# A change to a kernel

A Trainium2 kernel in raw Bass. Each change is traced through the code before it is run; then its result is given, and at the end why.

## The inputs

From the reference program:

~~~python
D_MODEL = 1024
BATCH = 1
SEQ = 512
DEPTH = 2
GRID_W = 64
CTX_LEN = 256
HEAD_DIM = 64
A_HEADS = 8
A_KV_HEADS = 2
C_HEADS = 8
C_KV_HEADS = 2
WINDOW = 128
BLOCK = 128
BRANCH_WIDTH = A_HEADS * HEAD_DIM
B_WIDTH = BRANCH_WIDTH
CONV_W = 3
N_BRANCH = 3
N_MOD = 6
ROPE_THETA = 10000.0
PEER_HEADS = 8
N_KEYS = 128
N_EXPERTS = N_KEYS * N_KEYS
PEER_TOPK = 16
PEER_QDIM = 256
PEER_BLOCK = 128
IN_COLS = (A_HEADS + 2 * A_KV_HEADS + C_HEADS + 2 * C_KV_HEADS) * HEAD_DIM + 3 * B_WIDTH + N_BRANCH * D_MODEL
DEEPNORM_ALPHA = (2 * DEPTH) ** 0.25
DEEPNORM_BETA = (8 * DEPTH) ** -0.25
LN_EPS = 1e-6
RMS_EPS = 1e-6
NEG_INF = -1e30
ATTN_SCALE = HEAD_DIM ** -0.5
kernel_name = 'hybrid_dit_gqa_conv_swa_peer'
_drawn_inputs = setup_inputs
def setup_inputs(seed: int = 0) -> dict:
    key = jax.random.key(seed)
    ks = jax.random.split(key, 21)
    L = DEPTH
    D = D_MODEL
    def nrm(k, shape, scale):
        return jax.random.normal(k, shape, jnp.float32) * scale
    return {
        'x': nrm(ks[0], (BATCH, SEQ, D), 1.0),
        'c': nrm(ks[1], (BATCH, D), 1.0),
        'ctx': nrm(ks[2], (BATCH, CTX_LEN, D), 1.0),
        'c_ctx': nrm(ks[3], (D,), 1.0),
        'w_mod': nrm(ks[4], (L, D, N_MOD * D), 0.5 * D ** -0.5),
        'b_mod': nrm(ks[5], (L, N_MOD * D), 0.02),
        'w_in': nrm(ks[6], (L, D, IN_COLS), D ** -0.5),
        'q_norm': 1.0 + nrm(ks[7], (L, HEAD_DIM), 0.02),
        'k_norm': 1.0 + nrm(ks[8], (L, HEAD_DIM), 0.02),
        'conv_w': nrm(ks[9], (L, CONV_W, B_WIDTH), CONV_W ** -0.5),
        'sink': nrm(ks[10], (L, C_HEADS), 0.5),
        'w_branch': nrm(ks[11], (L, N_BRANCH, BRANCH_WIDTH, D), DEEPNORM_BETA * BRANCH_WIDTH ** -0.5),
        'w_out': nrm(ks[12], (L, D, D), DEEPNORM_BETA * D ** -0.5),
        'ln1_g': 1.0 + nrm(ks[13], (L, D), 0.02),
        'ln1_b': nrm(ks[14], (L, D), 0.02),
        'w_pq': nrm(ks[15], (L, D, PEER_HEADS * PEER_QDIM), D ** -0.5),
        'sub_keys': nrm(ks[16], (L, PEER_HEADS, 2, N_KEYS, PEER_QDIM // 2), (PEER_QDIM // 2) ** -0.5),
        'u_tab': nrm(ks[17], (L, N_EXPERTS, D), D ** -0.5),
        'v_tab': nrm(ks[18], (L, N_EXPERTS, D), DEEPNORM_BETA * PEER_HEADS ** -0.5),
        'ln2_g': 1.0 + nrm(ks[19], (L, D), 0.02),
        'ln2_b': nrm(ks[20], (L, D), 0.02),
    }
def setup_inputs(seed=0):
    import zlib
    import numpy as np
    out = dict(_drawn_inputs(seed))
    spreads = {}
    factors = {'ctx': 8.0, 'c_ctx': 7.128, 'b_mod': 7.952, 'q_norm': 8.0, 'k_norm': 8.0, 'sink': 64.0}
    for name, (base, spread) in spreads.items():
        noise = np.random.default_rng([zlib.crc32(name.encode()), seed]).standard_normal(out[name].shape)
        drawn = base * np.exp(spread * noise) if base else spread * noise
        out[name] = __import__('jax').numpy.asarray(drawn.astype(out[name].dtype))
    for name, factor in factors.items():
        out[name] = (out[name] * factor).astype(out[name].dtype)
    return out
~~~

## The kernel

This version passes the check below. Parts that the changes do not touch are left out, as marked.

~~~python
from contextlib import ExitStack, contextmanager
import concourse.bass as bass
from concourse import mybir
P = 128
D = 1024
KD = D // P
LAYERS = 2
LAT, CTX = 4, 2
TILES = LAT + CTX
TOK = TILES * P
HD = 64
HEADS = 8
KV = 2
BW = HEADS * HD
BC = BW // P
QKV = 3 * BW
SCALE = HD ** -0.5
ALPHA = (2 * LAYERS) ** 0.25
# ... lines 19 to 24 stand in the diff
EXPERTS = NK * NK
UR, VR = 4, 8
GR = 4
GROUPS = TOPK // GR
# ... lines 29 to 33 left out
ds = bass.ds
class Chain:
# ... lines 36 to 40 left out
    def wait(self, alone=None):
        self.eng.wait_ge(self.sem, self.base + self.k)
        if alone is not None:
            self.eng.sem_inc(alone, 1)
    @contextmanager
    def loop(self, start, n, per):
        base, k = self.base, self.k
        with self.eng.Fori(start, start + n) as r:
            self.base, self.k = base + k + (r - start) * per, 0
            yield r
            assert self.k == per, ("increments of a round", self.k, "not", per)
        self.base, self.k = base, k + n * per
def hybrid_dit_peer(nc, x, ctx, cc, w_mod, b_mod, w_qkv, q_norm, k_norm, conv_w, sink, w_conv, w_gb,
                    w_out, ln1_g, ln1_b, w_pq, sub_keys, u_tab, v_tab, ln2_g, ln2_b, rope_c, rope_s,
                    out):
    with ExitStack() as stack:
        def sb(name, shape, dt=F32):
            return stack.enter_context(nc.sbuf_tensor(name, shape, dt))
        def sem(name):
            return stack.enter_context(nc.semaphore(name))
        x_all = sb("x_all", [P, TILES, D])
        ident = sb("ident", [P, P])
        zeros = sb("zeros", [P, P])
# ... lines 64 to 66 left out
        mask = sb("mask", [P, LAT, 2, P])
# ... lines 68 to 74 left out
        csilu = sb("csilu", [P, KD, 2])
# ... lines 76 to 86 left out
        arena = sb("arena", [P, AK * 256])
        def region(kb, *shape):
            n = 1
            for s in shape:
                n *= s
            a0 = int(kb * 256)
            assert a0 + n <= AK * 256, (kb, shape)
            v = arena[:, a0:a0 + n]
            if len(shape) == 2:
                return v.rearrange("p (a b) -> p a b", b=shape[1])
            if len(shape) == 3:
                return v.rearrange("p (a b c) -> p a b c", b=shape[1], c=shape[2])
            return v
        xT = region(0, KD, TOK)
        wqkv = region(24, KD, QKV)
# ... lines 102 to 113 left out
        rt = region(147, BW)
# ... lines 115 to 123 stand in the diff
        ysb = [region(92 + 2 * b, BW) for b in range(2)]
# ... lines 125 to 132 left out
        mT = region(96, KD, TOK)
        wout = region(120, KD, D)
# ... lines 135 to 148 stand in the diff
        sc = region(158, 2, P)
        sc2 = region(159, 2, P)
        cand = region(160, TOPK, TOPK)
        cand2 = region(161, TOPK, TOPK)
# ... lines 153 to 171 left out
        ps = stack.enter_context(nc.psum_tensor("ps", [P, 8 * BW], F32))
        def bank(b, lo=0, hi=BW):
            return ps[:, b * BW + lo:b * BW + hi]
        mods = nc.dram_tensor("mods", [LAYERS, 2, 6 * D], F32).ap()
        SH1, SC1, G1, SH2, SC2, G2 = range(6)
# ... lines 177 to 207 left out
        def give_credits(eng, who):
            for n in OWNER[who].split():
                if CREDIT[n]:
                    eng.sem_inc(s[n], CREDIT[n])
        def need(eng, name, n):
            eng.wait_ge(s[name], n + CREDIT.get(name, 0))
# ... lines 214 to 216 left out
        live = [TILES, LAT]
        block = stack.enter_context(nc.Block())
        @block.sync
        def _(sp):
# ... lines 221 to 250 stand in the diff
                        sp.dma_start(dst, src).then_inc(s["small_in"], 16)
# ... lines 252 to 258 stand in the diff
                        sp.wait_ge(s["cv_used"], 3 * BC * l + e - 3)
# ... lines 260 to 267 left out
                for j, src in enumerate((mod_row(l, 0, G1), mod_row(l, 1, G1), row_of(ln1_g[l:l + 1]), row_of(ln1_b[l:l + 1]))):
# ... lines 269 to 296 stand in the diff
            need(sp, "x_new", n_tiles[1] + LAT)
            sp.dma_start(out[0, (LAT - 1) * P:LAT * P, :], x_all[:, LAT - 1, :]).then_inc(s["x_out"], 16)
            sp.wait_ge(s["x_out"], 16 * LAT)
        @block.gpsimd
        def _(pool):
# ... lines 302 to 305 left out
            nc.gpsimd.memset(zeros[:], 0.0).then_inc(s["consts_made"], 1)
            nc.gpsimd.iota(iota16[:], [[1, TOPK]], base=0, channel_multiplier=0,
                           allow_small_or_imprecise_dtypes=True).then_inc(s["consts_made"], 1)
            nc.gpsimd.memset(mask[:], 0.0).then_inc(s["consts_made"], 1)
# ... lines 310 to 322 left out
            def head(i, i_idx, b):
                need(pool, "idx_done", i + 1)
                nc.gpsimd.tensor_copy(ist[b][:], idx[:, ds(i_idx * TOPK, TOPK)]).then_inc(s["idx_staged"], 1)
                pool.wait_ge(s["idx_staged"], i + 1)
                for q in range(GROUPS):
                    g = GROUPS * i + q
                    need(pool, "dots_done", UR * g)
                    pool.sem_inc(s["pool_turn"], 1)
                    for k in range(GR):
                        nc.gpsimd.indirect_dma_start(
                            ur[:, k, :], None, u_rows,
                            bass.IndirectOffsetOnAxis(ap=ist[b][:, q * GR + k:q * GR + k + 1], axis=0)
                        ).then_inc(u_in[k], 16)
                    need(pool, "v_used", g - 1)
                    pool.sem_inc(s["pool_turn"], 1)
                    for k in range(GR):
                        nc.gpsimd.indirect_dma_start(
                            vr[:, GR * (q % 2) + k, :], None, v_rows,
                            bass.IndirectOffsetOnAxis(ap=ist[b][:, q * GR + k:q * GR + k + 1], axis=0)
                        ).then_inc(v_in[GR * (q % 2) + k], 16)
# ... lines 343 to 348 left out
        def _(pe):
            give_credits(pe, "pe")
            pe.wait_ge(s["ident_made"], 2)
# ... lines 352 to 367 stand in the diff
                    pe.wait_ge(s["xm_done"], i + 1)
# ... lines 369 to 373 left out
                    pe.wait_ge(s["wqkv_in"], 16 * (l + 1))
# ... lines 375 to 390 left out
            def attend(u, t, branch, lat, yt_before):
                kT, v = (kTa, va) if branch == 0 else (kTc, vc)
                local = lat and branch == 1
                def scores(h):
                    hh = HEADS * u + h
# ... lines 396 to 403 left out
                    else:
                        if lat:
                            mm(bank(o, P, BW), q, kT[:, g, ds(t * P, 3 * P)])
# ... lines 407 to 415 stand in the diff
                    for j in range(first, TILES):
# ... lines 417 to 422 stand in the diff
                        need(pe, "y_done", u)
                    for j in range(first, TILES):
                        if branch == 0:
                            vj = v[:, j, g * HD:(g + 1) * HD]
                        elif j < 4:
                            vj = v[:, ds(t + (j - 1), 1), g * HD:(g + 1) * HD].rearrange("p o d -> p (o d)")
                        else:
                            vj = v[:, j + 2, g * HD:(g + 1) * HD]
# ... lines 431 to 443 stand in the diff
                for k in range(BC):
                    m = nc.tensor.transpose(bank(7, k * P, (k + 1) * P), ysb[branch][:, k * P:(k + 1) * P], ident[:])
# ... lines 446 to 460 left out
            def convolution(l):
                for c in range(BC):
                    if c or l:
                        need(pe, "cv_done", BC * l + c)
                    for j, name in enumerate(("xb_mm", "gc_mm", "gb_mm")):
# ... lines 466 to 470 left out
                        pe.sem_inc(s["cv_used"], 1)
            def merge(l):
                need(pe, "cv_done", BC * (l + 1))
                pe.wait_ge(s["yb_done"], BC * (l + 1))
                with pe.Fori(0, 4) as r:
                    for e6 in range(6):
# ... lines 477 to 480 left out
                        over_tokens(l, 4 * b, lambda k: gbw[b][:, k, :], xT, KD).then_inc(s["g_mm"], 1)
                        over_tokens(l, 4 * b + 2, lambda k: gbw[b][:, KD + k, :], yT[i], BC).then_inc(s["b_mm"], 1)
            def project_out(l):
                pe.wait_ge(s["mT_done"], 24 * (l + 1))
                pe.wait_ge(s["wout_in"], 16 * (l + 1))
                for t in range(live[l]):
                    need(pe, "y_read", n_tiles[l] + t - 1)
# ... lines 488 to 492 left out
            def turn_h(n):
                need(pe, "hn_done", n + 1)
                need(pe, "hT_done", n)
# ... lines 496 to 502 stand in the diff
                    for k in range(GR):
                        slot = GR * (q % 2) + k
                        pe.wait_ge(v_in[slot], 16 * (2 * i + q // 2 + 1))
                        pe.wait_ge(s["diag_done"], GR * g + k + 1)
                        mm(bank(0), dg[:, slot, :], vr[:, slot, 0:BW], False, True)
# ... lines 508 to 529 stand in the diff
                        m = mm(bank(7, k * P, (k + 1) * P), qT_sb[:, k, :],
# ... lines 531 to 560 stand in the diff
                    project(l, 0, LAT, True)
                    project(l, LAT, CTX, False)
# ... lines 563 to 568 left out
        def _(act):
            give_credits(act, "act")
            def copy(o, i, name):
                nc.scalar.copy(o, i).then_inc(s[name], 1)
# ... lines 573 to 602 left out
            def attend(u, t, branch, lat, l, yt_before):
                first = 0 if lat and branch == 0 else 1 if lat else 4
# ... lines 605 to 611 left out
                def evacuate(h):
                    hh = HEADS * u + h
# ... lines 614 to 650 left out
            def std(n):
                act.wait_ge(s["var_done"], n + 1)
                nc.scalar.activation(sd[:, 1:2], sd[:, 0:1], ACT.Sqrt).then_inc(s["std_done"], 1)
            def copy_hT(n):
# ... lines 655 to 661 stand in the diff
                    need(act, "dots_done", GR * (g + 1))
# ... lines 663 to 669 left out
                                             scale=coef[:, q % 2, k:k + 1]).then_inc(s["diag_done"], 1)
# ... lines 671 to 693 stand in the diff
                if route:
# ... lines 695 to 702 stand in the diff
                n0 = n_tiles[l]
# ... lines 704 to 714 stand in the diff
                    project(l, 0, TILES, True)
# ... lines 716 to 725 left out
        def _(dve):
            v = nc.vector
            give_credits(dve, "dve")
            ch = Chain(dve, s["v_chain"])
# ... lines 730 to 744 stand in the diff
                c = ropec[:, ds(t, 1), :].to_broadcast([P, n, HD])
# ... lines 746 to 755 left out
            def norm(q, n, at, g):
# ... lines 757 to 767 left out
            def project(l, lo, n, with_q, per):
                with ch.loop(lo, n, per) as t:
                    i = TILES * l + t
                    need(dve, "xt_mm", i)
                    xt = x_all[:, ds(t, 1), :].rearrange("p o d -> p (o d)")
# ... lines 773 to 884 left out
            def convolution(l):
# ... lines 886 to 889 left out
                for c in range(BC):
# ... lines 891 to 905 left out
                    v.tensor_tensor(yT[1][:, c, 0:w], ycv[:, 0:w], ps[:, 4 * BW:4 * BW + w], ALU.mult).then_inc(s["cv_done"], 1)
                    need(dve, "cv_done", BC * l + c + 1)
                    dve.sem_inc(s["yb_done"], 1)
            def merge(l, per):
                w = width[l]
                with ch.loop(0, 4, per) as r:
                    for e6 in range(6):
# ... lines 913 to 918 left out
                        if i == 0:
                            v.tensor_tensor(o, sg[b][:, 0:w], branch, ALU.mult).then_inc(s["m_evac"], 1)
                            need(dve, "m_evac", e + 1)
                            dve.sem_inc(s["mT_done"], 1)
                        else:
                            v.tensor_tensor(mtmp[:, 0:w], sg[b][:, 0:w], branch, ALU.mult).then_inc(s["m_evac"], 1)
# ... lines 925 to 933 stand in the diff
                    ch.inc(v.bn_stats(stats[:, half, :], xt[:, half * BW:(half + 1) * BW]))
                ch.wait(s["v_turn"])
# ... lines 936 to 941 stand in the diff
                ch.inc(v.tensor_scalar(xt, xt, mv[:, 0:1], rstd[:, 15:16], ALU.subtract, ALU.mult))
# ... lines 943 to 950 stand in the diff
                with ch.loop(0, live[l] // 2, per) as r:
# ... lines 952 to 972 stand in the diff
                    g = GROUPS * i + q
                    for k in range(GR):
                        dve.wait_ge(u_in[k], 16 * (g + 1))
                        v.tensor_tensor_reduce(ur[:, k, :], ur[:, k, :], h_cur, 1.0, 0.0, ALU.mult, ALU.add,
                                               dots[:, q % 2, k:k + 1]).then_inc(s["dots_done"], 1)
                def coefficients(q):
                    g = GROUPS * i + q
                    dve.wait_ge(s["gelu_done"], g + 1)
# ... lines 981 to 993 stand in the diff
                    ch.inc(v.max(v16[:, p, 0:8], sc[:, p, :]))
                ch.wait(s["v_turn"])
# ... lines 996 to 1009 stand in the diff
                ch.inc(v.tensor_tensor(cand, first, second, ALU.add))
                ch.wait(s["v_turn"])
                flat = cand.rearrange("p a b -> p (a b)")
                flat2 = cand2.rearrange("p a b -> p (a b)")
                ch.inc(v.max(top[:, 0:8], flat))
                ch.inc(v.tensor_copy(i16f[:], i16[:]))
                ch.wait(s["v_turn"])
# ... lines 1017 to 1019 left out
                ch.wait(s["v_turn"])
# ... lines 1021 to 1032 stand in the diff
                ch.wait()
# ... lines 1034 to 1046 left out
                ch.wait()
# ... lines 1048 to 1086 stand in the diff
                if l == 0:
# ... lines 1088 to 1093 stand in the diff
                else:
# ... lines 1095 to 1116 left out
def kernel(x, c, ctx, c_ctx, w_mod, b_mod, w_in, q_norm, k_norm, conv_w, sink, w_branch, w_out, ln1_g, ln1_b,
# ... lines 1118 to 1124 left out
    L = LAYERS
    w_in = np.asarray(w_in)
# ... lines 1127 to 1133 stand in the diff
    cv = w_in[..., QKV:QKV + 3 * BW].reshape(L, KD, P, 3, BC, P)[:, :, :, [0, 2, 1]]
    a["w_conv"] = cv.transpose(0, 4, 3, 2, 1, 5).reshape(L, 3 * BC, P, KD, P)
    gate = w_in[..., QKV + 3 * BW:].reshape(L, KD, P, 3, KD, P).transpose(0, 4, 3, 2, 1, 5)
# ... lines 1137 to 1152 left out
~~~

## The check

Each version is built for the chip and then run in the instruction-level simulator with its race detector on. The run must end, and the outputs must be finite and agree with the reference within bounds. A version can fail by a data race, a semaphore race, a deadlock, NaN or inf, wrong values, a read of memory that it has not written, or a refusal by the build. The simulator fills memory that was never written with NaN and refuses most reads of bytes that still belong to an earlier tile.

## Change 1, to the kernel above

~~~diff
--- before.py
+++ after.py
@@ -19,6 +19,8 @@
 EPS = 1e-6
 NEG = -1e30
 LOWEST = -3.4e38
+MB = 384
+MODS = 6 * D // MB
 PH = 8
 TOPK = 16
 NK = 128
@@ -115,9 +117,9 @@
         rq_a = region(149, BW)
         rq_c = region(151, BW)
         rk = region(153, BW)
-        wmod = [region(96 + 16 * b, KD, BW) for b in range(2)]
-        modrow = region(141, 2, BW)[0:2]
-        brow = region(145, 2, BW)[0:2]
+        wmod = [region(12 * b, KD, MB) for b in range(2)]
+        modrow = region(158, 2, MB)[0:2]
+        brow = region(161, 2, MB)[0:2]
         qz = [region(72 + 4 * b, HEADS, P) for b in range(2)]
         pr = [region(80 + 3 * b, TILES * P) for b in range(2)]
         pts = [region(86 + 3 * b, TILES, P) for b in range(2)]
@@ -135,14 +137,14 @@
         rows2 = region(154, 4, D)
         lt = region(72, D)
         wpq = region(0, KD, 2 * PH * P)
-        ur = region(64, UR, D)
-        vr = region(80, VR, D)
-        prow = region(112, 3, D)
-        ln2 = region(124, 2, D)
-        keys = region(132, 2 * PH, P)
-        hn = region(140, D)
-        hT = region(144, KD, P)
-        fx = region(148, D)
+        keys = region(64, 2 * PH, P)
+        fx = region(72, D)
+        prow = region(76, 3, D)
+        ln2 = region(88, 2, D)
+        ur = region(96, UR, D)
+        vr = region(112, VR, D)
+        hn = region(144, D)
+        hT = region(148, KD, P)
         dg = region(152, VR, P)
         q_sb = region(156, 2, P)
         qT_sb = region(157, 2, P)
@@ -221,30 +223,40 @@
             sp.dma_start(ccol[:], cc).then_inc(s["c_in"], 16)
             give_credits(sp, "sp")
             def modulation(l):
-                with sp.Fori(0, 6) as r:
+                def load(e, b):
+                    need(sp, "mod_mm", MODS * l + e - 1)
+                    need(sp, "mod_done", MODS * l + e - 1)
+                    sp.dma_start(wmod[b], w_mod[l, ds(e, 1)].rearrange("o p k n -> p (o k) n")
+                                 ).then_inc(s[f"wmod_in{b}"], 16)
+                    sp.dma_start(brow[:, b, :], b_mod[l:l + 1, ds(e * MB, MB)].partition_broadcast(2)[:, 0, :]
+                                 ).then_inc(s[f"bmod_in{b}"], 16)
+                def store(e, b):
+                    need(sp, "mod_done", MODS * l + e + 1)
+                    sp.dma_start(mods[l, :, ds(e * MB, MB)], modrow[:, b, :]).then_inc(s[f"mod_out{b}"], 16)
+                for b in range(2):
+                    load(b, b)
+                with sp.Fori(1, MODS // 2) as r:
                     for b in range(2):
-                        need(sp, "mod_mm", 12 * l + 2 * r + b - 1)
-                        need(sp, "mod_done", 12 * l + 2 * r + b - 1)
-                        sp.dma_start(wmod[b], w_mod[l, ds(2 * r + b, 1)].rearrange("o p k n -> p (o k) n")
-                                     ).then_inc(s[f"wmod_in{b}"], 16)
-                        sp.dma_start(brow[:, b, :], b_mod[l:l + 1, ds((2 * r + b) * BW, BW)].partition_broadcast(2)
-                                     ).then_inc(s[f"bmod_in{b}"], 16)
-                        if b == 1:
-                            for c in range(2):
-                                need(sp, "mod_done", 12 * l + 2 * r + c + 1)
-                                sp.dma_start(mods[l, :, ds((2 * r + c) * BW, BW)], modrow[:, c, :]
-                                             ).then_inc(s[f"mod_out{c}"], 16)
+                        load(2 * r + b, b)
+                        store(2 * r + (b - 2), b)
                 for b in range(2):
-                    need(sp, f"mod_out{b}", 16 * 6 * (l + 1))
+                    store(MODS - 2 + b, b)
+                for b in range(2):
+                    need(sp, f"mod_out{b}", 8 * MODS * (l + 1))
+            def mod_rows(l):
                 for kind in range(2):
                     for j, which in enumerate((SC1, SH1)):
                         sp.dma_start(rows1[:, 2 * kind + j, :], mod_row(l, kind, which)[:, 0, :]
                                      ).then_inc(s["rows1_in"], 16)
             def mixer(l):
                 if l == 1:
+                    need(sp, "sc_mm", PH * TILES)
+                    need(sp, "gate_done", PH * TILES)
+                    modulation(l)
+                    sp.dma_start(wqkv, w_qkv[l]).then_inc(s["wqkv_in"], 16)
                     need(sp, "x_new", TILES)
-                sp.dma_start(wqkv, w_qkv[l]).then_inc(s["wqkv_in"], 16)
-                if l == 0:
+                    mod_rows(l)
+                else:
                     sp.dma_start(x_all[:, 0:LAT, :], x.rearrange("o (t p) d -> p (o t) d", p=P)).then_inc(s["x_in"], 16)
                     sp.dma_start(x_all[:, LAT:TILES, :], ctx.rearrange("o (t p) d -> p (o t) d", p=P)).then_inc(s["x_in"], 16)
                     for dst, src in ((ropec[:], rope_c), (ropes[:], rope_s), (convw[:], conv_w)):
@@ -252,7 +264,9 @@
                     for dst, src in ((qn, q_norm), (kn, k_norm), (sinks, sink)):
                         for ll in range(LAYERS):
                             sp.dma_start(dst[:, ll, :], row_of(src[ll:ll + 1, :])[:, 0, :]).then_inc(s["small_in"], 16)
-                modulation(l)
+                    modulation(l)
+                    mod_rows(l)
+                    sp.dma_start(wqkv, w_qkv[l]).then_inc(s["wqkv_in"], 16)
                 need(sp, "yT_done", n_att[l] + 2 * live[l])
                 for e in range(3 * BC):
                     if e >= 4:
@@ -269,28 +283,36 @@
                     sp.dma_start(rows2[:, j, :], src[:, 0, :]).then_inc(s["rows2_in"], 16)
             def peer(l):
                 n0 = n_tiles[l]
-                sp.wait_ge(s["x_mid"], n0 + live[l])
+                sp.wait_ge(s["mT_done"], 24 * (l + 1))
                 sp.dma_start(prow[:, 0, :], mod_row(l, 0, SC2)[:, 0, :]).then_inc(s["prow_in"], 16)
                 sp.dma_start(prow[:, 1, :], mod_row(l, 0, SH2)[:, 0, :]).then_inc(s["prow_in"], 16)
                 sp.dma_start(wpq, w_pq[l]).then_inc(s["wpq_in"], 16)
                 sp.dma_start(keys, sub_keys[l]).then_inc(s["keys_in"], 16)
                 for j, src in enumerate((ln2_g, ln2_b)):
                     sp.dma_start(ln2[:, j, :], row_of(src[l:l + 1])[:, 0, :]).then_inc(s["ln2_in"], 16)
+                def next_rows(t):
+                    need(sp, "hn_done", n0 + t)
+                    for j, which in enumerate((SC2, SH2)):
+                        sp.dma_start(prow[:, j, :], mods[l, ds(t // LAT, 1), which * D:(which + 1) * D].partition_broadcast(P)[:, 0, :]
+                                     ).then_inc(s["prow_in"], 16)
                 def g2_row(t):
-                    need(sp, "x_new", n0 + t)
+                    need(sp, "f_read", n0 + t)
                     sp.dma_start(prow[:, 2, :], mods[l, ds(t // LAT, 1), G2 * D:(G2 + 1) * D].partition_broadcast(P)[:, 0, :]
                                  ).then_inc(s["g2_in"], 16)
-                with sp.Fori(0, live[l] - 1) as t:
+                def store(t):
+                    need(sp, "x_new", n0 + t + 1)
+                    sp.dma_start(out[0, ds(t * P, P), :], x_all[:, ds(t, 1), :].rearrange("p o d -> p (o d)")
+                                 ).then_inc(s["x_out"], 16)
+                next_rows(1)
+                g2_row(0)
+                with sp.Fori(1, live[l] - 1) as t:
+                    next_rows(t + 1)
                     g2_row(t)
-                    need(sp, "hn_done", n0 + t + 1)
-                    for j, which in enumerate((SC2, SH2)):
-                        sp.dma_start(prow[:, j, :], mods[l, ds((t + 1) // LAT, 1), which * D:(which + 1) * D].partition_broadcast(P)[:, 0, :]
-                                     ).then_inc(s["prow_in"], 16)
                     if l == 1:
-                        need(sp, "x_new", n0 + t + 1)
-                        sp.dma_start(out[0, ds(t * P, P), :], x_all[:, ds(t, 1), :].rearrange("p o d -> p (o d)")
-                                     ).then_inc(s["x_out"], 16)
+                        store(t - 1)
                 g2_row(live[l] - 1)
+                if l == 1:
+                    store(LAT - 2)
             for l in range(LAYERS):
                 mixer(l)
                 peer(l)
@@ -352,16 +374,17 @@
             pe.wait_ge(s["consts_made"], 3 + 2 * LAT)
             def mm(o, lhsT, rhs, first=True, last=True):
                 return nc.tensor.matmul(o, lhsT, rhs, start=first, stop=last, skip_group_check=True)
+            def mod_block(l, r, b):
+                pe.wait_ge(s[f"wmod_in{b}"], 16 * (MODS // 2 * l + r + 1))
+                need(pe, "mod_done", MODS * l + 2 * r + b - 1)
+                for k in range(KD):
+                    m = mm(bank(6 + b)[0:2, 0:MB], csilu[:, k, :], wmod[b][:, k, :], k == 0, k == KD - 1)
+                m.then_inc(s["mod_mm"], 1)
             def modulation(l):
-                if l == 0:
-                    pe.wait_ge(s["c_silu"], 1)
-                with pe.Fori(0, 6) as r:
+                pe.wait_ge(s["c_silu"], 1)
+                with pe.Fori(0, MODS // 2) as r:
                     for b in range(2):
-                        pe.wait_ge(s[f"wmod_in{b}"], 16 * (6 * l + r + 1))
-                        need(pe, "mod_done", 12 * l + 2 * r + b - 1)
-                        for k in range(KD):
-                            m = mm(bank(b)[0:2, :], csilu[:, k, :], wmod[b][:, k, :], k == 0, k == KD - 1)
-                        m.then_inc(s["mod_mm"], 1)
+                        mod_block(l, r, b)
             def project(l, lo, n, with_q):
                 with pe.Fori(lo, lo + n) as t:
                     i = TILES * l + t
@@ -407,9 +430,8 @@
                         m = mm(bank(o + 1, 0, 2 * P), q, kT[:, g, 6 * P:8 * P])
                     m.then_inc(s["s_mm"], 1)
                 first = 0 if lat and branch == 0 else 1 if lat else 4
-                def values(h):
+                def turn_p(h):
                     hh = HEADS * u + h
-                    g = h // (HEADS // KV)
                     need(pe, "p_done", hh + 1)
                     need(pe, "pta_done", hh)
                     need(pe, "ptb_done", hh)
@@ -417,6 +439,9 @@
                         m = nc.tensor.transpose(bank(4 + j // 4, (j % 4) * P, (j % 4 + 1) * P),
                                                 pr[h % 2][:, j * P:(j + 1) * P], ident[:])
                     m.then_inc(s["pt_mm"], 1)
+                def values(h):
+                    hh = HEADS * u + h
+                    g = h // (HEADS // KV)
                     need(pe, "pta_done", hh + 1)
                     need(pe, "ptb_done", hh + 1)
                     if h == 0:
@@ -431,13 +456,15 @@
                         m = mm(bank(6, h * HD, (h + 1) * HD), pts[h % 2][:, j, :], vj, j == first, j == TILES - 1)
                     m.then_inc(s["pv_mm"], 1)
                 pe.wait_ge(s["qz_done"], u + 1)
-                for h in range(HEADS + 1):
+                for h in range(HEADS + 2):
                     if h < HEADS:
                         scores(h)
                     if h == 2 and yt_before:
                         turn_y(u - 1, 1 - branch)
-                    if h >= 1:
-                        values(h - 1)
+                    if h >= 2:
+                        values(h - 2)
+                    if 1 <= h <= HEADS:
+                        turn_p(h - 1)
             def turn_y(u, branch):
                 need(pe, "y_done", u + 1)
                 need(pe, "yT_done", u)
@@ -496,7 +523,7 @@
                 for k in range(KD):
                     m = nc.tensor.transpose(bank(4, k * P, (k + 1) * P), hn[:, k * P:(k + 1) * P], ident[:])
                 m.then_inc(s["ht_mm"], 1)
-            def head(i, h, gather, route):
+            def head(i, h, gather, route, begins=None, mod=False):
                 j = i + PH if gather else i
                 def sum_group(q):
                     g = GROUPS * i + q
@@ -508,22 +535,18 @@
                         m = mm(bank(1), dg[:, slot, :], vr[:, slot, BW:D], False, True)
                     m.then_inc(s["v_used"], 1)
                 if route:
+                    if begins is not None:
+                        turn_h(begins + 1)
                     need(pe, "hT_done", (j // PH) + 1)
                     need(pe, "q_copied", j)
                     for k in range(KD):
                         m = mm(bank(6, 0, 2 * P), hT[:, k, :], wpq[:, k, ds(h * (2 * P), 2 * P)], k == 0, k == KD - 1)
                     m.then_inc(s["q_mm"], 1)
-                if gather:
-                    sum_group(0)
-                if route:
                     need(pe, "q_copied", j + 1)
                     need(pe, "qT_copied", j)
                     for k in range(2):
                         m = nc.tensor.transpose(bank(6, (2 + k) * P, (3 + k) * P), q_sb[:, k, :], ident[:])
                     m.then_inc(s["qT_mm"], 1)
-                if gather:
-                    sum_group(1)
-                if route:
                     need(pe, "qT_copied", j + 1)
                     need(pe, "sc_copied", j)
                     for k in range(2):
@@ -531,30 +554,39 @@
                                keys[:, ds(2 * h + k, 1), :].rearrange("p o n -> p (o n)"))
                     m.then_inc(s["sc_mm"], 1)
                 if gather:
-                    sum_group(2)
-                    sum_group(3)
-            def heads(n, gather, route):
-                with pe.Fori(0, PH // 2) as r:
+                    if begins is not None:
+                        clear_sum(begins)
+                    for q in range(GROUPS):
+                        sum_group(q)
+                        if mod and q % 2:
+                            mod_block(1, h, q // 2)
+            def heads(n, gather, route, mod=False):
+                first = 0
+                if gather:
+                    first = 1
                     for b in range(2):
-                        head(PH * n + 2 * r + b, 2 * r + b, gather, route)
+                        head(PH * n + b, b, gather, route, n if b == 0 else None, mod)
+                with pe.Fori(first, PH // 2) as r:
+                    for b in range(2):
+                        head(PH * n + 2 * r + b, 2 * r + b, gather, route, None, mod)
             def clear_sum(n):
                 need(pe, "f_read", n)
                 for b in range(2):
-                    mm(bank(b), zeros[:], wpq[:, 0, 0:BW], True, False)
+                    mm(bank(b), zeros[:], vr[:, 0, 0:BW], True, False)
             def peer(l):
                 n0 = n_tiles[l]
                 pe.wait_ge(s["wpq_in"], 16 * (l + 1))
                 pe.wait_ge(s["keys_in"], 16 * (l + 1))
                 turn_h(n0)
                 heads(n0, False, True)
-                with pe.Fori(0, live[l] - 1) as t:
-                    clear_sum(n0 + t)
-                    turn_h(n0 + t + 1)
+                heads(n0, True, True)
+                with pe.Fori(1, live[l] - 1) as t:
                     heads(n0 + t, True, True)
-                clear_sum(n0 + live[l] - 1)
-                heads(n0 + live[l] - 1, True, False)
+                if l == 0:
+                    need(pe, "sc_copied", PH * TILES)
+                heads(n0 + live[l] - 1, True, False, l == 0)
+            modulation(0)
             for l in range(LAYERS):
-                modulation(l)
                 if l == 0:
                     project(l, 0, TILES, True)
                 else:
@@ -655,7 +687,7 @@
                 need(act, "ht_mm", n + 1)
                 need(act, "q_mm", PH * n)
                 copy(hT.rearrange("p a b -> p (a b)"), ps[:, 4 * BW:6 * BW], "hT_done")
-            def head(i, gather, route):
+            def head(i, gather, route, begins=None, norm=None):
                 j = i + PH if gather else i
                 def gelu(q):
                     g = GROUPS * i + q
@@ -671,23 +703,23 @@
                 if gather:
                     gelu(0)
                 if route:
+                    if begins is not None:
+                        copy_hT(begins + 1)
                     need(act, "q_mm", j + 1)
                     copy(q_sb.rearrange("p a b -> p (a b)"), bank(6, 0, 2 * P), "q_copied")
+                    need(act, "qT_mm", j + 1)
+                    need(act, "sc_mm", j)
+                    copy(qT_sb.rearrange("p a b -> p (a b)"), bank(6, 2 * P, 4 * P), "qT_copied")
+                    need(act, "sc_mm", j + 1)
+                    need(act, "top_done", j)
+                    copy(sc.rearrange("p a b -> p (a b)"), bank(7, 0, 2 * P), "sc_copied")
                 if gather:
                     gelu(1)
                     diagonals(0)
-                if route:
-                    need(act, "qT_mm", j + 1)
-                    need(act, "sc_mm", j)
-                    copy(qT_sb.rearrange("p a b -> p (a b)"), bank(6, 2 * P, 4 * P), "qT_copied")
-                if gather:
+                    if norm is not None:
+                        std(norm)
                     gelu(2)
                     diagonals(1)
-                if route:
-                    need(act, "sc_mm", j + 1)
-                    need(act, "gate_done", j)
-                    copy(sc.rearrange("p a b -> p (a b)"), bank(7, 0, 2 * P), "sc_copied")
-                if gather:
                     gelu(3)
                     diagonals(2)
                     diagonals(3)
@@ -695,8 +727,13 @@
                     need(act, "top_done", j + 1)
                     nc.scalar.activation(te[:], top[:], ACT.Exp, bias=ntop[:], accum_out=tsum[:, 0:1]
                                          ).then_inc(s["exp_done"], 1)
-            def heads(n, gather, route):
-                with act.Fori(0, PH // 2) as r:
+            def heads(n, gather, route, norm=None):
+                first = 0
+                if gather:
+                    first = 1
+                    for b in range(2):
+                        head(PH * n + b, gather, route, *((n, norm) if b == 0 else ()))
+                with act.Fori(first, PH // 2) as r:
                     for b in range(2):
                         head(PH * n + 2 * r + b, gather, route)
             def peer(l):
@@ -704,11 +741,10 @@
                 norm0 = 2 * n0 + live[l]
                 copy_hT(n0)
                 heads(n0, False, True)
-                with act.Fori(0, live[l] - 1) as t:
-                    copy_hT(n0 + t + 1)
-                    heads(n0 + t, True, True)
-                    std(norm0 + t)
-                heads(n0 + live[l] - 1, True, False)
+                heads(n0, True, True)
+                with act.Fori(1, live[l] - 1) as t:
+                    heads(n0 + t, True, True, norm0 + t - 1)
+                heads(n0 + live[l] - 1, True, False, norm0 + live[l] - 2)
                 std(norm0 + live[l] - 1)
             for l in range(LAYERS):
                 if l == 0:
@@ -730,15 +766,12 @@
             dve.wait_ge(s["c_sig"], 1)
             dve.wait_ge(s["consts_made"], 3 + 2 * LAT)
             v.tensor_tensor(csilu[:], csig[:], ccol[:], ALU.mult).then_inc(s["c_silu"], 1)
-            def modulation(l):
-                with dve.Fori(0, 6) as r:
-                    for b in range(2):
-                        e = 12 * l + 2 * r + b
-                        need(dve, "mod_mm", e + 1)
-                        dve.wait_ge(s[f"bmod_in{b}"], 16 * (6 * l + r + 1))
-                        need(dve, f"mod_out{b}", 16 * (6 * l + r))
-                        v.tensor_tensor(modrow[:, b, :], bank(b)[0:2, :], brow[:, b, :], ALU.add
-                                        ).then_inc(s["mod_done"], 1)
+            def mod_block(l, r, b):
+                need(dve, "mod_mm", MODS * l + 2 * r + b + 1)
+                dve.wait_ge(s[f"bmod_in{b}"], 16 * (MODS // 2 * l + r + 1))
+                need(dve, f"mod_out{b}", 16 * (MODS // 2 * l + r))
+                v.tensor_tensor(modrow[:, b, :], bank(6 + b)[0:2, 0:MB], brow[:, b, :], ALU.add
+                                ).then_inc(s["mod_done"], 1)
             def rope(o, q, t, n, dup):
                 q4 = q.rearrange("p (h f) -> p h f", f=HD)
                 r4 = rt[:, 0:n * HD].rearrange("p (h f) -> p h f", f=HD)
@@ -925,9 +958,10 @@
                             need(dve, "m_evac", e + 1)
                             v.tensor_tensor(o, o, mtmp[:, 0:w], ALU.add).then_inc(s["mT_done"], 1)
                             dve.wait_ge(s["mT_done"], e + 1)
-            def residual_norm(n, xt, y, gate, gamma, beta, tmp, read, done):
-                v.tensor_tensor(tmp, y, gate, ALU.mult).then_inc(s[read[0]], 1)
-                need(dve, *read)
+            def norm_read(y, gate, tmp, name, count):
+                v.tensor_tensor(tmp, y, gate, ALU.mult).then_inc(s[name], 1)
+                need(dve, name, count)
+            def norm_stats(xt, tmp):
                 ch.inc(v.scalar_tensor_tensor(out=xt, in0=xt, scalar=ALPHA, in1=tmp, op0=ALU.mult, op1=ALU.add))
                 ch.wait(s["v_turn"])
                 for half in range(2):
@@ -936,6 +970,7 @@
                 ch.inc(v.bn_aggr(mv[:], stats[:].rearrange("p a b -> p (a b)")))
                 ch.wait()
                 v.tensor_scalar(sd[:, 0:1], mv[:, 1:2], 1.0, EPS, ALU.mult, ALU.add).then_inc(s["var_done"], 1)
+            def norm_apply(n, xt, gamma, beta, name, count):
                 dve.wait_ge(s["std_done"], n + 1)
                 ch.inc(v.reciprocal(rstd[:, 15:16], sd[:, 1:2]))
                 ch.wait()
@@ -943,8 +978,8 @@
                 ch.wait()
                 ch.inc(v.tensor_tensor(xt, xt, gamma, ALU.mult))
                 ch.wait()
-                v.tensor_tensor(xt, xt, beta, ALU.add).then_inc(s[done[0]], 1)
-                need(dve, *done)
+                v.tensor_tensor(xt, xt, beta, ALU.add).then_inc(s[name], 1)
+                need(dve, name, count)
             def out_norm(l, per):
                 n0 = n_tiles[l]
                 dve.wait_ge(s["rows2_in"], 64 * (l + 1))
@@ -952,21 +987,22 @@
                     for b in range(2):
                         t = 2 * r + b
                         dve.wait_ge(s["y_mm"], n0 + t + 1)
-                        residual_norm(2 * n0 + t, x_all[:, ds(t, 1), :].rearrange("p o d -> p (o d)"),
-                                      ps[:, 2 * b * BW:2 * (b + 1) * BW],
-                                      rows2[:, ds(t // LAT, 1), :].rearrange("p o d -> p (o d)"), rows2[:, 2, :], rows2[:, 3, :],
-                                      lt, ("y_read", n0 + t + 1), ("x_mid", n0 + t + 1))
+                        xt = x_all[:, ds(t, 1), :].rearrange("p o d -> p (o d)")
+                        norm_read(ps[:, 2 * b * BW:2 * (b + 1) * BW],
+                                  rows2[:, ds(t // LAT, 1), :].rearrange("p o d -> p (o d)"), lt, "y_read", n0 + t + 1)
+                        norm_stats(xt, lt)
+                        norm_apply(2 * n0 + t, xt, rows2[:, 2, :], rows2[:, 3, :], "x_mid", n0 + t + 1)
             def next_h(n, t):
                 dve.wait_ge(s["prow_in"], 32 * (n + 1))
                 need(dve, "ht_mm", n)
-                xt = x_all[:, ds(t, 1), :].rearrange("p o d -> p (o d)") if not isinstance(t, int) else x_all[:, t, :]
+                xt = tile_of(t)
                 ch.inc(v.scalar_tensor_tensor(out=hn, in0=prow[:, 0, :], scalar=1.0, in1=xt, op0=ALU.add, op1=ALU.mult))
                 ch.wait()
                 v.tensor_tensor(hn, hn, prow[:, 1, :], ALU.add).then_inc(s["hn_done"], 1)
                 need(dve, "hn_done", n + 1)
                 dve.sem_inc(s["v_turn"], 1)
             h_cur = ps[:, 2 * BW:4 * BW]
-            def head(i, at, gather, route, l):
+            def head(i, at, gather, route, l, begins=None, norm=None, mod=None):
                 j = i + PH if gather else i
                 at_j = at + PH if gather else at
                 def group_dots(q):
@@ -981,13 +1017,38 @@
                     v.tensor_tensor(coef[:, q % 2, :], gl[:, q % 2, :], gates[:, ds(at * TOPK + q * GR, GR)], ALU.mult
                                     ).then_inc(s["coef_done"], 1)
                 if gather:
-                    for q in range(GROUPS):
-                        group_dots(q)
-                        if q:
-                            coefficients(q - 1)
-                if not route:
-                    coefficients(GROUPS - 1)
-                    return
+                    group_dots(0)
+                    if begins is not None:
+                        n, t = begins
+                        if norm is not None:
+                            ends_read(n - 1, l)
+                        if route:
+                            next_h(n + 1, t + 1)
+                    group_dots(1)
+                    coefficients(0)
+                    if norm is not None:
+                        norm_stats(tile_of(t - 1), fx)
+                if route:
+                    highest_of_keys(j, gather)
+                if gather:
+                    group_dots(2)
+                    coefficients(1)
+                    if norm is not None:
+                        norm_apply(norm, tile_of(t - 1), ln2[:, 0, :], ln2[:, 1, :], "x_new", n)
+                    if mod is not None:
+                        mod_block(1, mod, 0)
+                if route:
+                    highest_of_sums(j)
+                if gather:
+                    group_dots(3)
+                    coefficients(2)
+                    if mod is not None:
+                        mod_block(1, mod, 1)
+                    if not route:
+                        coefficients(3)
+                if route:
+                    experts(j, at_j, l, (lambda: coefficients(3)) if gather else None)
+            def highest_of_keys(j, gather):
                 need(dve, "sc_copied", j + 1)
                 dve.sem_inc(s["v_turn"], 1)
                 for p in range(2):
@@ -996,14 +1057,14 @@
                 for p in range(2):
                     ch.inc(v.max_index(i16[:, p, 0:8], v16[:, p, 0:8], sc[:, p, :]))
                     ch.inc(v.match_replace(sc2[:, p, :], v16[:, p, 0:8], sc[:, p, :], LOWEST))
-                if gather:
-                    coefficients(GROUPS - 1)
                 ch.wait(s["v_turn"])
                 for p in range(2):
                     ch.inc(v.max(v16[:, p, 8:16], sc2[:, p, :]))
                 ch.wait(s["v_turn"])
                 for p in range(2):
                     ch.inc(v.max_index(i16[:, p, 8:16], v16[:, p, 8:16], sc2[:, p, :]))
+                ch.wait()
+            def highest_of_sums(j):
                 wide = lambda a, b: a.to_broadcast([P, TOPK, TOPK])
                 first = v16[:, 0, :].rearrange("p (a o) -> p a o", o=1).to_broadcast([P, TOPK, TOPK])
                 second = v16[:, 1, :].rearrange("p (o a) -> p o a", o=1).to_broadcast([P, TOPK, TOPK])
@@ -1021,12 +1082,16 @@
                 v.max(top[:, 8:16], flat2).then_inc(s["top_done"], 1)
                 need(dve, "top_done", j + 1)
                 dve.sem_inc(s["v_turn"], 1)
+            def experts(j, at_j, l, between):
+                flat2 = cand2.rearrange("p a b -> p (a b)")
                 ch.inc(v.max_index(pos[:, 8:16], top[:, 8:16], flat2))
                 ch.wait()
                 ch.inc(v.tensor_scalar(ab[:, 0, :], pos[:], 4, None, ALU.logical_shift_right))
                 ch.inc(v.tensor_scalar(ab[:, 1, :], pos[:], TOPK - 1, None, ALU.bitwise_and))
                 ch.wait()
                 ch.inc(v.tensor_copy(abf[:], ab[:]))
+                if between is not None:
+                    between()
                 ch.wait()
                 ch.inc(v.tensor_tensor(eq, abf[:].rearrange("p a (k o) -> p (a k) o", o=1).to_broadcast([P, 2 * TOPK, TOPK]),
                                        iota16[:].rearrange("p (o k) -> p o k", o=1).to_broadcast([P, 2 * TOPK, TOPK]), ALU.is_equal))
@@ -1048,39 +1113,49 @@
                 v.tensor_scalar(gates[:, ds(at_j * TOPK, TOPK)], te[:], tsum[:, 1:2], None, ALU.mult
                                 ).then_inc(s["gate_done"], 1)
                 need(dve, "gate_done", j + 1)
-            def heads(n, t, gather, route, l):
-                per = 2 * R_CHAIN if route else 0
-                with ch.loop(0, PH // 2, per) as r:
+            def heads(n, t, gather, route, l, norm=None, mod=False):
+                first = 0
+                if gather:
+                    first = 1
                     for b in range(2):
-                        head(PH * n + 2 * r + b, PH * t + 2 * r + b, gather, route, l)
+                        head(PH * n + b, PH * t + b, gather, route, l, (n, t) if b == 0 else None,
+                             norm if b == 0 else None, b if mod else None)
+                dve.sem_inc(s["v_turn"], 1)
+                with ch.loop(first, PH // 2 - first, 2 * R_CHAIN if route else 0) as r:
+                    for b in range(2):
+                        head(PH * n + 2 * r + b, PH * t + 2 * r + b, gather, route, l, mod=2 * r + b if mod else None)
             R_CHAIN = 26
-            def tile_begins(n):
+            def tile_of(t):
+                return x_all[:, ds(t, 1), :].rearrange("p o d -> p (o d)")
+            def tile_begins():
                 ch.inc(v.tensor_copy(h_cur, hn))
                 ch.wait()
-            def tile_ends(n, t, l, norm0):
+            def ends_read(n, l):
                 need(dve, "v_used", GROUPS * PH * (n + 1))
                 dve.wait_ge(s["g2_in"], 16 * (n + 1))
-                dve.wait_ge(s["ln2_in"], 32 * (l + 1))
-                xt = x_all[:, ds(t, 1), :].rearrange("p o d -> p (o d)") if not isinstance(t, int) else x_all[:, t, :]
-                residual_norm(norm0 + t, xt, ps[:, 0:D], prow[:, 2, :], ln2[:, 0, :], ln2[:, 1, :], fx,
-                              ("f_read", n + 1), ("x_new", n + 1))
+                norm_read(ps[:, 0:D], prow[:, 2, :], fx, "f_read", n + 1)
             def peer(l, per):
                 n0 = n_tiles[l]
                 norm0 = 2 * n0 + live[l]
+                dve.wait_ge(s["ln2_in"], 32 * (l + 1))
                 next_h(n0, 0)
                 heads(n0, 0, False, True, l)
-                with ch.loop(0, live[l] - 1, per) as t:
-                    tile_begins(n0 + t)
-                    next_h(n0 + t + 1, t + 1)
-                    heads(n0 + t, t, True, True, l)
-                    tile_ends(n0 + t, t, l, norm0)
+                tile_begins()
+                heads(n0, 0, True, True, l)
+                with ch.loop(1, live[l] - 2, per) as t:
+                    tile_begins()
+                    heads(n0 + t, t, True, True, l, norm0 + t - 1)
                 t = live[l] - 1
-                tile_begins(n0 + t)
-                heads(n0 + t, t, True, False, l)
-                tile_ends(n0 + t, t, l, norm0)
+                tile_begins()
+                heads(n0 + t, t, True, False, l, norm0 + t - 1, l == 0)
+                ends_read(n0 + t, l)
+                norm_stats(tile_of(t), fx)
+                norm_apply(norm0 + t, tile_of(t), ln2[:, 0, :], ln2[:, 1, :], "x_new", n0 + t + 1)
             for l in range(LAYERS):
-                modulation(l)
-                need(dve, "mod_mm", 12 * (l + 1))
+                if l == 0:
+                    with dve.Fori(0, MODS // 2) as r:
+                        for b in range(2):
+                            mod_block(l, r, b)
                 for b in (0, 5):
                     ch.inc(v.memset(kTc[:, :, b * P:(b + 1) * P], 0.0))
                     ch.inc(v.memset(vc[:, b, :], 0.0))
@@ -1088,6 +1163,7 @@
                     dve.wait_ge(s["x_in"], 32)
                     dve.wait_ge(s["small_in"], 16 * 9)
                 ch.wait()
+                need(dve, "mod_mm", MODS * (l + 1))
                 dve.wait_ge(s["rows1_in"], 64 * (l + 1))
                 if l == 0:
                     project(l, 0, TILES, True, 27)
@@ -1127,7 +1203,7 @@
     rows_first = lambda w, k: w.reshape(L, k, P, -1).transpose(0, 2, 1, 3)
     cc = np.stack([np.asarray(c)[0], np.asarray(c_ctx)])
     a["cc"] = cc.reshape(2, KD, P).transpose(2, 1, 0)
-    a["w_mod"] = np.asarray(w_mod).reshape(L, KD, P, 12, BW).transpose(0, 3, 2, 1, 4)
+    a["w_mod"] = np.asarray(w_mod).reshape(L, KD, P, MODS, MB).transpose(0, 3, 2, 1, 4)
     kc = QKV - 2 * P
     a["w_qkv"] = rows_first(np.concatenate([w_in[..., 0:BW], w_in[..., BW:BW + 2 * P], w_in[..., kc:QKV],
                                             w_in[..., BW + 2 * P:kc]], -1), KD)
~~~

### Trace

1. Hunks in order.
   - MB=384, MODS=16.
   - `wmod` moves to KiB 0-24, `modrow` to 158-161, `brow` to 161-164.
   - Peer buffers are re-laid: `keys` 64, `fx` 72, `prow` 76, `ln2` 88, `ur` 96, `vr` 112, `hn` 144, `hT` 148.
   - SP: modulation becomes load/store; layer 1's runs after `sc_mm` and `gate_done` reach PH*TILES. Peer loads begin on `mT_done`; row loads and stores are re-ordered.
   - PE: `mod_block` uses banks 6 and 7; `values` splits into `turn_p` and `values`; `head` gains `begins` and `mod`; `clear_sum` takes `vr` as its moving operand.
   - ACT: `copy_hT` and `std` move into heads; `sc` waits on `top_done`.
   - DVE: the norm splits in three, the head into pieces, with `mod_block` inside the last tile.
   - Host: `w_mod` is reshaped to 16 blocks.

2. Space and shapes. `wmod[b]` is 8*384 floats = 12 KiB, so 0-12 and 12-24. `modrow` and `brow` are 768 floats = 3 KiB each. The matmul writes `bank(6 + b)[0:2, 0:MB]`, 1536 bytes, within one bank. The `brow` source is [1,384] broadcast to [2,1,384] and indexed to [2,384], which fits. `brow` ends at 164 KiB; AK's value is left out, so the total cannot be formed.

3. Does modulation of layer 0 keep its counts? Loads 0 and 1, then r=1..7 loads 2..15 and stores 0..13, then stores 14 and 15. Each `mod_out{b}` gets 8 completions = 128, matching `8 * MODS * (l + 1)`. PE waits for 16*(r+1). DVE's round r waits for `mod_out` 16*r, which store r-1 supplies. Counts agree.

4. Layer 1's loads into `wmod` at 0-24 lie over `wpq` (0-64). `need(sp, "sc_mm", PH * TILES)` means all 48 route heads have multiplied, so `wpq` and `keys` have no later use by `q` or `sc`. `clear_sum` no longer reads `wpq`. `wqkv` at 24-72 follows the same wait. No overlap there.

5. Peer buffers loaded on `mT_done`. `wpq` goes to 0-64, `keys` to 64-72, `prow` and `ln2` to 76-96; `mT` at 96-120 and `wout` at 120-152 stay readable. `hn` at 144 overlaps `wout`, but DVE writes it after `out_norm`, which waits for `y_mm` of every live tile. `fx` and `lt` share 72 on one engine, with chain waits between.

6. Attention order: at h=2, PE issues scores(2), turn_y, values(0), turn_p(1); at h=9, values(7). `pts` has two slots; turn_p(h-1) follows values(h-2), and the slot of h-1 was read by values(h-3) earlier. The evacuation lines are left out, but the printed order leaves each PE wait satisfiable.

7. Chain counts: the first two heads are unrolled, then 3 rounds of 52; a tile holds 1 + 1 + 8*26 + the norm's 7, the same sum as before for `per`. The assert stays satisfied.

8. `clear_sum` now does `mm(bank(b), zeros[:], vr[:, 0, 0:BW], True, False)`. Who writes slot 0 of `vr`, and what orders that with this read? Pool's `head` gathers into `vr[:, GR * (q % 2) + k, :]` and signals `v_in`. For the first head of tile 0, i=0, q=0, g=0: Pool needs `idx_done` 1, `dots_done` 0 and `v_used` -1, so it issues the four V gathers, slot 0 among them, soon after the first expert indices exist. These do not wait for `clear_sum`.

9. PE, same head: `turn_h(1)`, the q, qT and sc matmuls of j=8, then `clear_sum(0)`, whose only wait is `need(pe, "f_read", n)`. The wait `pe.wait_ge(v_in[slot], 16 * (2 * i + q // 2 + 1))`, here v_in[0] >= 16, stands in `sum_group(0)`, after `clear_sum`.

10. Can another wait order them indirectly? `turn_h(1)` needs `hn_done` 2, and DVE makes it after `group_dots(0)`, which waits for `u_in[k]` >= 16. Those are U gathers; a V gather is issued later, and the Trainium skill's DMA page says only the full 16, not an intermediate value, shows a DMA's data has landed. No printed line other than PE's waits on `v_in`. So the read is not after the write.

11. Is the read before the write instead? The gather would need a wait that includes `clear_sum`; with g=0 it has none. At a middle tile n=2, i=16, g=64: the gather needs `v_used` >= 63, and group 62 finishes before `clear_sum(2)`. Again neither side is ordered. The multiplication by zeros does not excuse this: the bytes are read while they may be written.

12. Does slot 0 hold unwritten bytes at tile 0? KiB 112-116 held part of `mT`, which DVE wrote, so NaN from unwritten memory is not the cause.

13. Last tile of layer 0, `mod=True`, h=0. DVE: group_dots(2), coefficients(1), `mod_block(1, mod, 0)`; PE issues that block after sum_group(1), whose diagonals ACT can make after gelu(2). The first block closes.

14. The second: DVE does group_dots(3), coefficients(2), `mod_block(1, mod, 1)`, then coefficients(3). `mod_block` needs `mod_mm` 16+2 = 18. PE gives the 18th increment only after sum_group(3), which needs `diag_done` of group 3. Those diagonals scale by `coef` for q=3, which DVE writes after the `mod_block`. ACT's wait on `coef_done` is in left-out lines; if it is there as the data flow requires, DVE, PE and ACT wait in a ring. That is a second fault, in tile 5 of layer 0.

15. Norm placement: `ends_read(n-1)` needs `v_used` of the whole earlier tile, whose last coefficients were given through `between`. ACT's `std` follows diagonals(0), and DVE's `norm_stats` follows coefficients(0). That order runs through.

16. Weighing. The unordered read of `vr` slot 0 occurs at the first gathered head of layer 0, and no wait on any schedule orders it. The ring of step 14 is reached five tiles later, and rests partly on an unseen line. The race detector should meet the `vr` race first; a hang is the alternative should the detector not flag that access.

Verdict before the run: it fails with a data race (chance of passing: 3 in 100).

### Result

The version failed with a data race.

~~~text
RaceCondition: Single-core race (core 0)
READ(arena) without proper synchronization with prior op WRITE(arena) that updates v_in0 to 16, but this READ only waited on v_in0 >= 0. The prior op is SDMA packets on SWDGE queue 0 (qPoolDynamic) engines 0,1,2,3,4,5,6,7,8,9,10,11,12,13,14,15 (#4 on engine 0).
Prior Instruction I-515 :  PL DMACopy out=[dt.float32@arena_set+28672:[[43520, 128], [1, 1024]]] in=[dt.float32@in_v_tab_set:[[1024, 32768], [1, 1024]], dt.uint32@ist0_set:[[16, 128], [1, 1]], R[Pool_last_index_513]] queue=qPoolDynamic mode=Copy oob_is_err=True cce_op=AluOpType.bypass single_packet=False ant_dge_precooked=False  update:S[v_in0]+=16
Current Instruction I-2667 :  PE Matmult wait:S[f_read]>=1 out=[dt.float32@ps_set:[[4096, 128], [1, 512]]] in=[dt.float32@arena_set+28672:[[43520, 128], [1, 512]], dt.float32@zeros_set:[[128, 128], [1, 128]]] start_tensor_calc=True stop_tensor_calc=False tile_size=(128, 128) tile_position=(0, 0) 
~~~

## Trying a fix

Steps 8 to 10 found this race: I-515 is the Pool gather that raises v_in0 to 16, I-2667 the `clear_sum` matmul, with only its f_read wait, reading `vr` slot 0 at arena+28672. A repair needs a stable finite operand; `mask` is one. Step 14's ring is opened by putting `coefficients(3)` ahead of the second `mod_block`.

~~~diff
--- before.py
+++ after.py
@@ -573,5 +573,5 @@
                 need(pe, "f_read", n)
                 for b in range(2):
-                    mm(bank(b), zeros[:], vr[:, 0, 0:BW], True, False)
+                    mm(bank(b), zeros[:], mask[:, 0:2, :, :].rearrange("p a b c -> p (a b c)"), True, False)
             def peer(l):
                 n0 = n_tiles[l]
@@ -1043,8 +1043,8 @@
                     group_dots(3)
                     coefficients(2)
+                    if not route:
+                        coefficients(3)
                     if mod is not None:
                         mod_block(1, mod, 1)
-                    if not route:
-                        coefficients(3)
                 if route:
                     experts(j, at_j, l, (lambda: coefficients(3)) if gather else None)
~~~

`mask[:, 0:2, :, :]` gives 2*2*128 = 512 finite columns outside the arena, likely complete once PE has waited for `consts_made` at 3 + 2*LAT, so no gather or load overlaps the clearing read. With `coefficients(3)` first, ACT can finish the diagonals that PE's last block follows. Chain counts and space stay as they were. The main risk is a further fault in the moved buffers or in left-out lines, hidden until now by this early race. Chance of passing: 70 in 100.

The patched version passed the check.

The run confirms that the race is gone and that the patched version ends with right values; it was not run on a chip. The patch cures the race and adds no wait. The lines that fill `mask` after its memset are left out, so that PE's wait on `consts_made` covers them rests on the count and on the pass, not on printed code. The swap on DVE was not tested alone, so the pass does not prove that step 14's ring would have hung; the try took it as certain, though ACT's `coef_done` wait is left out. The modulation blocks stay inside the last tile, so no part of the change is given up.

## Why change 1 failed

The rule comes from the message: a read needs a wait that orders it with another engine's earlier write.

Before the change the operand was `wpq`, guarded by `pe.wait_ge(s["wpq_in"], 16 * (l + 1))`. Layer 1's early `wmod` loads may now overwrite it during layer 0's last tile, so some other operand was called for.

On a chip the harm is likely nil (not run): `zeros` times finite old or new bytes gives 0 either way, and the later `sum_group` has its wait. Likely only the checker objects.

The trace in hindsight. The verdict before the run was right. Steps 8 to 11 decided it. The message's row of 43520 floats is 170 KiB, which settles step 2's open total: `brow` ends at 164. Step 7 rested on the left-out `per`, and step 14 on ACT's left-out `coef_done` wait. Step 14's ring was not run by itself; 16+2 = 18 recounts. The patched version removes that order on DVE: `coefficients(3)` now precedes `mod_block(1, mod, 1)`, while PE still issues its block after `sum_group(3)`.

To carry over. When a matmul by zeros gets a new dummy operand, check who writes those bytes and whether waits, direct or through other engines, order each write before or after the read, since the race detector counts the read even though its values are multiplied by zero.
